# A change to a kernel

A Trainium2 kernel in raw Bass. Each change is traced through the code before it is run; then its result is given, and at the end why.

## The inputs

From the reference program:

~~~python
D_MODEL = 2048
BATCH = 1
SEQ = 256
DEPTH = 1
GLA_HEADS = 4
GLA_HEAD_K = D_MODEL // (2 * GLA_HEADS)
GLA_HEAD_V = D_MODEL // GLA_HEADS
GLA_GATE_RANK = 16
GLA_GATE_NORMALIZER = 16.0
GLA_CHUNK = 64
GLA_QK_W = GLA_HEADS * GLA_HEAD_K
GLA_V_W = GLA_HEADS * GLA_HEAD_V
DSA_HEADS = 16
DSA_HEAD_DIM = D_MODEL // DSA_HEADS
DSA_LATENT = 256
DSA_TOPK = 256
DSA_Q_BLOCK = 128
IDX_HEADS = 16
IDX_DIM = 64
DSA_Q_W = DSA_HEADS * DSA_LATENT
REL_BUCKETS = 32
REL_MAX_DIST = 128
D_FF = 4 * D_MODEL
N_MOD = 6
EPS = 1e-6
IN_SIZES = (GLA_QK_W, GLA_QK_W, GLA_V_W, GLA_GATE_RANK, GLA_V_W,
            DSA_Q_W, DSA_LATENT, IDX_HEADS * IDX_DIM, IDX_DIM, IDX_HEADS,
            D_MODEL, D_MODEL)
N_IN = sum(IN_SIZES)
kernel_name = "hybrid_gla_dsa_gated_parallel"
_drawn_inputs = setup_inputs
def setup_inputs(seed: int = 0) -> dict:
    key = jax.random.key(seed)
    ks = jax.random.split(key, 17)
    f32 = jnp.float32
    D = D_MODEL
    nrm = lambda k, shape, s: jax.random.normal(k, shape, f32) * s
    return {
        "x": nrm(ks[0], (BATCH, SEQ, D), 1.0),
        "c": nrm(ks[1], (BATCH, D), 1.0),
        "w_mod": nrm(ks[2], (DEPTH, D, N_MOD * D), 0.5 * D ** -0.5),
        "b_mod": nrm(ks[3], (DEPTH, N_MOD * D), 0.02),
        "norm1_g": 1.0 + nrm(ks[4], (DEPTH, D), 0.02),
        "w_in": nrm(ks[5], (DEPTH, D, N_IN), D ** -0.5),
        "w_gate_up": nrm(ks[6], (DEPTH, GLA_GATE_RANK, GLA_QK_W), GLA_GATE_RANK ** -0.5),
        "b_gate": nrm(ks[7], (DEPTH, GLA_QK_W), 0.1),
        "gla_norm_g": 1.0 + nrm(ks[8], (DEPTH, GLA_HEAD_V), 0.02),
        "kv_norm_g": 1.0 + nrm(ks[9], (DEPTH, DSA_LATENT), 0.02),
        "w_uv": nrm(ks[10], (DEPTH, DSA_HEADS, DSA_LATENT, DSA_HEAD_DIM), DSA_LATENT ** -0.5),
        "w_out": nrm(ks[11], (DEPTH, D, D), D ** -0.5),
        "norm2_g": 1.0 + nrm(ks[12], (DEPTH, D), 0.02),
        "w_ff1": nrm(ks[13], (DEPTH, D, D_FF), D ** -0.5),
        "w_ff2": nrm(ks[14], (DEPTH, D_FF, D), D_FF ** -0.5),
        "rel_bias": nrm(ks[15], (REL_BUCKETS, DSA_HEADS), 0.5),
        "final_g": 1.0 + nrm(ks[16], (D,), 0.02),
    }
def setup_inputs(seed=0):
    import zlib
    import numpy as np
    out = dict(_drawn_inputs(seed))
    spreads = {}
    factors = {'norm1_g': 8.0,
     'b_gate': 8.0,
     'gla_norm_g': 21.529,
     'kv_norm_g': 46.727,
     'norm2_g': 18.574,
     'rel_bias': 18.617,
     'final_g': 24.891}
    for name, (base, spread) in spreads.items():
        noise = np.random.default_rng([zlib.crc32(name.encode()), seed]).standard_normal(out[name].shape)
        drawn = base * np.exp(spread * noise) if base else spread * noise
        out[name] = __import__('jax').numpy.asarray(drawn.astype(out[name].dtype))
    for name, factor in factors.items():
        out[name] = (out[name] * factor).astype(out[name].dtype)
    return out
~~~

## The kernel

This version passes the check below. Parts that the changes do not touch are left out, as marked.

~~~python
from contextlib import ExitStack
import numpy as np
import concourse.bass as bass
from concourse import mybir
F32 = mybir.dt.float32
F32R = mybir.dt.float32r
U8 = mybir.dt.uint8
ACT = mybir.ActivationFunctionType
ALU = mybir.AluOpType
AX_X = mybir.AxisListType.X
P = 128
D = 2048
S = 256
T = S // P
KT = D // P
W = 512
PIECES = 8
PK = KT // PIECES
# ... lines 19 to 22 left out
H_DSA, LAT, HD = 16, 256, 128
# ... lines 24 to 29 left out
MW = 512
MODS = N_MOD * D // MW
MOD_FIRST = 2 * D // MW
GROUPS = D // W
# ... lines 34 to 44 left out
C_IQ, C_Q, C_K, C_V, C_QL, C_RG, C_GD, C_WO, C_FF = 1, 3, 5, 7, 11, 19, 27, 31, 35
CHUNKS = C_FF + 32
MOD_FROM = 2
JOINT = 0
MOD_ORDER = [n // 2 + (D // MW if n % 2 == 0 else 0) for n in range(MOD_FIRST)]
LEVELS = [1, 2, 4, 8, 16, 32, 64]
PLAN = [(2, 14, 1), (16, 2, 2), (20, 2, 4), (28, 8, 1), (36, 8, 3), (60, 7, 1)]
def group_slot(c):
    return (c - C_FF) % 8
def pa_uses(c):
    sums = int(mod_ends(c))
    if c == 0:
        return GROUPS
    if c == 2:
        return 3
    if 3 <= c <= 11:
        return 1 + sums
    if 12 <= c <= 15:
        return 3 + sums
    if 16 <= c <= 19:
        return 2 + sums
    if 20 <= c <= 27:
        return sums
    if is_gt_stage(c):
        return 1 + sums
    if C_WO < c < C_FF:
        return sums
    if c == C_FF:
        return GROUPS // 2
    if c > C_FF:
        return 1 if 1 <= group_slot(c) <= 4 else 0
    return 0
def pb_uses(c):
    if c == 0:
        return MOD_FIRST
    if c == C_FF:
        return GROUPS // 2
# ... lines 82 to 87 left out
    if c == 8:
        return 2
    if 9 <= c <= 11:
# ... lines 91 to 101 stand in the diff
    return C_GD + 1 <= c <= C_WO
def prefix(f, start=0):
    out = [start]
    for c in range(CHUNKS + 8):
        out.append(out[-1] + f(c))
    return out
SETUP_PA = 1
SETUP_PB = 1
PA_AT, PB_AT = prefix(pa_uses, SETUP_PA), prefix(pb_uses, SETUP_PB)
MOD_AT = prefix(lambda c: mod_ops(c) // PK, MOD_FIRST * PIECES)
FF1_AT = prefix(lambda c: int(c > C_FF and 1 <= group_slot(c) <= 4))
class Pos:
    def __init__(self, first, i=0, stride=0):
        self.first, self.i, self.stride = first, i, stride
        self.n = self.at(range(CHUNKS + 16))
    def at(self, table):
        per = table[self.first + self.stride] - table[self.first]
        return table[self.first] + self.i * per if per else table[self.first]
def run_plan(eng, chunk):
    for first, body, times in PLAN:
# ... lines 122 to 145 left out
def build_layer(nc, x, c, w_mod, b_mod, norm1_g, w_in, w_gate_up, b_gate, gla_norm_g, kv_norm_g,
# ... lines 147 to 162 left out
    with ExitStack() as ctx:
        def sem(name):
            return ctx.enter_context(nc.semaphore(name))
        base = (nc.sbuf_base + 63) // 64 * 64
        KIB = 1024
        at = [base]
# ... lines 169 to 190 left out
        m_sum = place("m_sum", [P, 2, MW])
        r_att = region(6)
        m_sum_b = place("m_sum_b", [P, 2, MW], F32, r_att)
# ... lines 194 to 210 left out
        bias = place("bias", [P, H_DSA, S], F32, r_act + 16 * KIB)
        gate_x = place("gate_x", [P, 8, S], F32, r_act + 16 * KIB)
        gate_e = place("gate_e", [P, 8, S], F32, r_act + 24 * KIB)
# ... lines 214 to 236 left out
        gate1_row = place("gate1_row", [P, D], F32, r_g)
        gate2_row = place("gate2_row", [P, D], F32, r_g + 8 * KIB)
# ... lines 239 to 241 left out
        ones = place("ones", [P, P])
# ... lines 243 to 250 left out
        c_act = place("c_act", [P, KT])
        c_tmp = place("c_tmp", [P, 3, KT])
        iw = place("iw", [P, T, H_IDX])
        st = place("st", [P, 64])
# ... lines 255 to 260 left out
        root, eps = st[:, 28:28 + T], st[:, 36:37]
        ssq_parts = st[:, 40:40 + T * GROUPS].rearrange("p (t j) -> p t j", t=T)
        acc = ctx.enter_context(nc.psum_tensor("acc", [P, 2, T, W], F32))
        pa = ctx.enter_context(nc.psum_tensor("pa", [P, 2, W], F32))
        pb = ctx.enter_context(nc.psum_tensor("pb", [P, 2, W], F32))
        raw_landed = [sem(f"raw_landed{n}") for n in range(RING)]
        hi_ready = sem("hi_ready")
        lo_ready = sem("lo_ready")
        pe_used = sem("pe_used")
        pa_full, pa_read = sem("pa_full"), sem("pa_read")
        pb_full, pb_read = sem("pb_full"), sem("pb_read")
        z_full = sem("z_full")
# ... lines 273 to 278 stand in the diff
        normed_ready = [sem(f"normed_ready{t}") for t in range(T)]
        h_full_ready = sem("h_full_ready")
        x_ssq, root_ready = sem("x_ssq"), sem("root_ready")
        scale_ready = sem("scale_ready")
        h_hi_ready, h_lo_ready = sem("h_hi_ready"), sem("h_lo_ready")
        rows_stored, bias_landed = sem("rows_stored"), sem("bias_landed")
        kv_ssq, misc_ready, kv_chain = sem("kv_ssq"), sem("misc_ready"), sem("kv_chain")
        gate_chain, gate_l_ready = sem("gate_chain"), sem("gate_l_ready")
        decay_ready = sem("decay_ready")
        score_zero, score_steps = sem("score_zero"), sem("score_steps")
        score_masked, topk_steps, mask_ready = sem("score_masked"), sem("topk_steps"), sem("mask_ready")
        wuv_landed = sem("wuv_landed")
        v_ready = sem("v_ready")
        level_diff, level_exp, level_ready = sem("level_diff"), sem("level_exp"), sem("level_ready")
        att_zero = sem("att_zero")
        dsa_steps, prob_ready, inv_ready = sem("dsa_steps"), sem("prob_ready"), sem("inv_ready")
        o_ssq, o_steps = sem("o_ssq"), sem("o_steps")
        gate_steps, merge_steps = sem("gate_steps"), sem("merge_steps")
        split_hi = sem("split_hi")
        diag_ready = sem("diag_ready")
        final_row_landed = sem("final_row_landed")
        x_again = sem("x_again")
        res_steps = sem("res_steps")
        norm_steps = sem("norm_steps")
        square_ready = sem("square_ready")
        out_ready, out_stored = sem("out_ready"), sem("out_stored")
        def raw_count(pos, p):
# ... lines 306 to 311 stand in the diff
            if p + AHEAD < PIECES:
                return pos, p + AHEAD
            return Pos(pos.first + 1, pos.i, pos.stride), p + AHEAD - PIECES
        def width(pos, p=0):
            return MISC if pos.first == JOINT and p % RING < 2 else W
        def h_psum(k, g):
            if k == 0:
                return pa, pa_full, pa_read, PA_AT[0] + g
            if g % 2 == 0:
                return pa, pa_full, pa_read, PA_AT[C_FF] + g // 2
            return pb, pb_full, pb_read, PB_AT[C_FF] + g // 2
        block = ctx.enter_context(nc.Block())
        @block.sync
        def _(sp):
            sp.dma_start(c_act[:, :], c_v).then_inc(c_landed, 16)
            def load_first_mod(n):
                m = MOD_ORDER[n]
                for q in range(PIECES):
                    if n * PIECES + q >= RING:
                        sp.wait_ge(mod_done, (n * PIECES + q - RING + 1) * PK)
                    sp.dma_start(m_raw[:, q % RING, :, :],
                                 w_mod_v[:, q * PK:(q + 1) * PK, m * MW:(m + 1) * MW]).then_inc(
                                     mod_landed[q % RING], 16)
            def load(n, p, view, col, row=0):
                sp.wait_ge(lo_ready, PIECES * n + p - RING + 1)
                k = row + p * PK
                sp.dma_start(w_raw[:, p % RING, :, :], view[:, bass.ds(k, PK), bass.ds(col, W)]).then_inc(
# ... lines 339 to 371 left out
            with sp.Fori(0, FF // D) as g:
                for j in range(D // W):
                    for p in range(PIECES):
                        load(g * 8 + (C_FF + j), p, w_ff1_v, g * D + j * W)
                for j in range(D // W):
                    for p in range(PIECES):
                        load(g * 8 + (C_FF + 4 + j), p, w_ff2_v, j * W, g * KT)
            for j in range(GROUPS):
                cols = slice(j * W, (j + 1) * W)
                sp.wait_ge(out_ready, j + 1)
                sp.dma_start(out_v[:, :, cols], normed[:, :, cols]).then_inc(out_stored, 16)
            sp.wait_ge(out_stored, 16 * GROUPS)
# ... lines 384 to 390 stand in the diff
                [H_DSA, P, KEYS])).then_inc(rows_stored, 16)
            def load_mod(n, q, col):
                pool.wait_ge(mod_done, n * PK + (1 - RING) * PK)
                pool.dma_start(m_raw[:, q % RING, :, :],
                               w_mod_v[:, q * PK:(q + 1) * PK, bass.ds(col, MW)]).then_inc(mod_late[q % RING], 16)
            def load_mods(start, stop):
                for n in range(start, stop):
                    load_mod(n, n % PIECES, n // PIECES * MW)
            def mod_piece(c):
                return MOD_FIRST * PIECES + (c - MOD_FROM) * PIECES // 2
# ... lines 401 to 418 left out
            pool.wait_ge(pa_full, PA_AT[12])
            pool.wait_ge(pb_full, PB_AT[12])
            for half in range(2):
                src = bass.AP(tensor=bias_rows_h, offset=P - 1 + half * 8 * P * KEYS,
                              ap=[[KEYS - 1, P], [P * KEYS, 8], [1, S]])
                pool.dma_start(bias[:, 8 * half:8 * half + 8, :], src).then_inc(bias_landed, 16)
# ... lines 425 to 431 left out
            load_mods(mod_piece(C_WO + 1), MODS * PIECES)
            pool.wait_ge(pb_full, PB_AT[35])
# ... lines 434 to 436 left out
        def _(act):
            def high(pos, p):
                s = p % RING
                act.wait_ge(raw_landed[s], raw_count(pos, p))
                if not (pos.first == JOINT and p < RING):
# ... lines 442 to 447 stand in the diff
                (onehot[:, :], onehot_d), (table[:, :], rel_bias),
                (vec_rows[0:mod_rows, :], b_mod.rearrange("l (a p) -> (l a) p", p=P)),
# ... lines 450 to 452 left out
                (gate_up[:, :], w_gate_up.rearrange("l r n -> (l r) n")),
                (kv_g[:, :], kv_norm_g.to_broadcast([P, LAT])),
# ... lines 455 to 462 stand in the diff
            def part_squares(j):
                cols = slice(j * W, (j + 1) * W)
# ... lines 465 to 467 left out
            def normalise(k):
                take_root(ssq_x, D, norm_steps, NORM_STEPS * k + 1)
                act.wait_ge(norm_steps, NORM_STEPS * (k + 1))
                for g in range(GROUPS):
                    cols = slice(g * W, (g + 1) * W)
                    nc.scalar.activation(normed[:, 1, cols], xs[:, 1, cols], ACT.Copy,
                                         scale=rin_x[:, 1:2]).then_inc(normed_ready[1], 1)
                    if k and g % 2:
                        h_high(k, g // 2)
            def h_high(k, g):
                ps, fulls, frees, use = h_psum(k, g)
                act.wait_ge(fulls, use + 1)
                act.wait_ge(scale_ready, k * GROUPS + g + 1)
                if k or g:
                    act.wait_ge(h_lo_ready, k * GROUPS + g)
# ... lines 483 to 488 left out
                act.wait_ge(h_full_ready, 3 * (k * GROUPS + g + 1))
# ... lines 490 to 492 left out
            def take(pos, func, to=None):
                prev = pos.n - 1
                act.wait_ge(pe_used, PIECES * prev + PIECES)
                if pos.first == C_FF + 1:
                    act.wait_ge(h_lo_ready, 2 * GROUPS)
# ... lines 498 to 510 left out
            def chunk(pos):
                c = pos.first
                for p in range(PIECES):
# ... lines 514 to 521 left out
                    if p == 0 and c == C_FF:
                        part_squares_of(3, 1)
                        normalise(1)
                    at_, q = later(pos, p)
                    if at_.first < CHUNKS:
                        high(at_, q)
                    if c == C_FF and p in (1, 3):
# ... lines 529 to 534 stand in the diff
                            for t in range(T):
                                nc.scalar.activation(junk[:, t, 0:LAT], z[:, t, 0:LAT], ACT.Square,
                                                     accum_out=ssq_kv[:, t:t + 1]).then_inc(kv_ssq, 1)
                            take_root(ssq_kv, LAT, kv_ssq, T)
                        if p == 2:
                            act.wait_ge(pa_full, PA_AT[2] + 1)
                            nc.scalar.activation(kvt[:, :, :].rearrange("p a s -> p (a s)"), pa[:, 0, :], ACT.Copy)
                            nc.scalar.activation(ikt[:, :], pa[:, 1, 0:S], ACT.Copy)
                            nc.scalar.activation(a_t[:, :], pa[0:RANK, 1, S:2 * S], ACT.Copy).then_inc(pa_read, 1)
                        if p == 3:
# ... lines 545 to 562 stand in the diff
                        to = (iqt, qt, kt)[(c - 2) // 2][:, half:half + 4, :]
                        if c == 6:
                            act.wait_ge(score_steps, 4 * H_IDX // 2)
                        ins = copy_pa(to, DK ** -0.5 if c in (4, 5) else 1.0)
                        ins.then_inc(pa_read, 1)
                    if c in (3, 4) and 3 <= p <= 6:
                        k = 4 * (c - 3) + p - 3
                        act.wait_ge(pb_full, PB_AT[3] + k + 1)
                        if k:
                            act.wait_ge(score_steps, 4 * k)
                        ins = nc.scalar.activation(relu[:, :, :], pb[:, :, 0:KEYS], ACT.Relu)
                        ins.then_inc(pb_read, 1)
                    if c in (5, 6) and p in (3, 5):
                        k = 2 * (c - 5) + (p - 3) // 2
                        act.wait_ge(pb_full, PB_AT[5] + k + 1)
                        act.wait_ge(rows_stored, 16)
                        ins = nc.scalar.activation(vals[:, :, k * W:(k + 1) * W], pb[:, :, :], ACT.Copy)
                        ins.then_inc(pb_read, 1)
                    if 8 <= c <= 11 and p in (1, 2):
                        k = 2 * (c - 8) + p - 1
                        act.wait_ge(level_diff, k + 1)
                        nc.scalar.activation(level[k % 2][:, :, :], level[k % 2][:, :, :], ACT.Exp,
                                             scale=1.0 / 16.0).then_inc(level_exp, 1)
                    if 12 <= c <= 19:
                        u = pos.n - 12
                        if p == 1:
                            act.wait_ge(pa_full, pos.at(PA_AT) + 1)
                            ins = copy_pa(q_lat[:, :, :])
                            ins.then_inc(pa_read, 1)
                        if p == 3 and c <= 15:
                            act.wait_ge(pa_full, pos.at(PA_AT) + 2)
# ... lines 594 to 597 left out
                        if p == 4:
                            act.wait_ge(dsa_steps, u * DSA_STEPS + DSA_STEPS)
                            for e in range(2):
                                for t, (a, b) in enumerate(((0, P), (P, KEYS))):
                                    n = 2 * e + t
                                    nc.scalar.activation(logit[:, e, a:b], logit[:, e, a:b], ACT.Exp,
                                                         bias=neg_top[:, 2 * t + e:2 * t + e + 1],
                                                         accum_out=total[:, n:n + 1]).then_inc(prob_ready, 1)
                        last = 2 if c > 15 else 3
                        if p == 6:
                            act.wait_ge(pa_full, pos.at(PA_AT) + last)
                            ins = nc.scalar.activation(prob_t[:, :, :], pa[:, :, 0:KEYS], ACT.Copy)
                            ins.then_inc(pa_read, 1)
                        if p == 7:
                            act.wait_ge(pb_full, pos.at(PB_AT) + 2)
                            act.wait_ge(inv_ready, u + 1)
                            for e in range(2):
                                for t in range(T):
                                    n = 2 * e + t
                                    ins = nc.scalar.activation(y_dsa[:, t, bass.ds((u * 2 + e) * HD, HD)],
# ... lines 618 to 633 stand in the diff
            def part_squares_of(j, k):
                act.wait_ge(res_steps, 2 * (j + 1) + (2 * 16 - 2 * 4) * (k - 1) + (2 * 4 if k > 1 else 0))
                part_squares(j)
            act.wait_ge(x_landed, 16 * T)
# ... lines 638 to 647 stand in the diff
            act.wait_ge(pe_used, 2 * PIECES - 2)
            act.wait_ge(h_lo_ready, GROUPS)
            nc.scalar.activation(z[:, :, 0:MISC], acc[:, 0, :, 0:MISC], ACT.Copy).then_inc(z_full, 1)
# ... lines 651 to 655 left out
        def _(dve):
# ... lines 657 to 662 left out
            def mod_add(count, j, sums=m_sum):
                q = j % PIECES
                r = q % RING
                if j < MOD_FIRST * PIECES:
                    dve.wait_ge(mod_landed[r], 16 * (j // RING + 1))
                else:
                    dve.wait_ge(mod_late[r], count * (16 // RING) + (16 - (MOD_FIRST * PIECES + r) * (16 // RING)))
                for a in range(PK):
                    k = q * PK + a
                    s, b = m_raw[:, r, a, :], sums[:, a, :]
                    if q == 0:
                        ins = nc.vector.tensor_scalar(b, s, c_act[:, k:k + 1], None, ALU.mult)
                    else:
# ... lines 676 to 681 stand in the diff
                                              vec_cols[:, bass.ds(m * MB, MB)], ALU.add)
                ins.then_inc(free, 1)
            def inverse_root(of, to, n, count, step, start):
                mean, y, a = st[:, 30:30 + T], st[:, 32:32 + T], st[:, 34:34 + T]
                nc.vector.tensor_scalar(mean, of, 1.0 / n, EPS, ALU.mult, ALU.add).then_inc(step, 1)
                dve.wait_ge(root_ready, count)
# ... lines 688 to 693 left out
                nc.vector.scalar_tensor_tensor(to, a, 1.5, y, ALU.add, ALU.mult).then_inc(step, 1)
            def norm_root(k):
                dve.wait_ge(x_ssq, T * GROUPS * (k + 1))
                nc.vector.tensor_reduce(ssq_x, ssq_parts, AX_X, ALU.add).then_inc(norm_steps, 1)
                dve.wait_ge(norm_steps, NORM_STEPS * k + 1)
                inverse_root(ssq_x, rin_x, D, ROOT_X[k], norm_steps, NORM_STEPS * k + 1)
                dve.wait_ge(norm_steps, NORM_STEPS * (k + 1))
            def normalise(k, g):
                cols = slice(g * W, (g + 1) * W)
                nc.vector.tensor_scalar(normed[:, 0, cols], xs[:, 0, cols], rin_x[:, 0:1], None,
                                        ALU.mult).then_inc(normed_ready[0], 1)
            def h_low(k, g):
                dve.wait_ge(h_hi_ready, k * GROUPS + g + 1)
                nc.vector.tensor_tensor(h_lo[:, 4 * g:4 * g + 4, :].rearrange("p a s -> p (a s)"),
                                        full[:, :, :].rearrange("p a s -> p (a s)"),
                                        h_hi[:, 4 * g:4 * g + 4, :].rearrange("p a s -> p (a s)").bitcast(F32),
                                        ALU.subtract).then_inc(h_lo_ready, 1)
# ... lines 711 to 715 left out
            def level_start(k):
                e = level[k % 2]
                if k >= 2:
                    dve.wait_ge(*((pa_full, PA_AT[7 + k // 2] + 1) if k % 2 == 0 else
# ... lines 720 to 747 left out
            def chunk(pos):
                c = pos.first
                for p in range(PIECES):
# ... lines 751 to 768 left out
                    if c == 3 and p == 3:
                        dve.wait_ge(gate_l_ready, 1)
                        nc.vector.scalar_tensor_tensor(gate_x[:, :, :], gate_x[:, :, :], 0.0, gate_e[:, :, :],
                                                       ALU.min, ALU.subtract).then_inc(gate_chain, 1)
                    if c == 3 and p == 7:
                        dve.wait_ge(gate_chain, 3)
# ... lines 775 to 780 left out
                    if c in (3, 4) and 3 <= p <= 6:
                        k = 4 * (c - 3) + p - 3
                        dve.wait_ge(pb_read, PB_AT[3] + k + 1)
                        for e in range(2):
                            for t, (a, b) in enumerate(((0, P), (P, KEYS))):
# ... lines 786 to 788 left out
                                nc.vector.scalar_tensor_tensor(
                                    score[:, a:b], relu[:, e, a:b], iw[:, t, 2 * k + e:2 * k + e + 1],
                                    score[:, a:b], ALU.mult, ALU.add).then_inc(score_steps, 1)
                    if c == 5:
                        topk_round(p)
                        if p == 7:
# ... lines 795 to 805 stand in the diff
                        if p == 0:
                            if c == 8:
                                nc.vector.memset(att[:, :, :, :], 0.0).then_inc(att_zero, 1)
                                dve.wait_ge(pa_read, PA_AT[8])
                                dve.wait_ge(decay_ready, 1)
                            level_start(a)
                        if p == 1:
                            level_start(b)
                            if c == 8:
                                level_take(0, pb, pb_read, pb_full, PB_AT[8], lambda: dve.wait_ge(att_zero, 1))
                        if p == 2:
# ... lines 817 to 826 stand in the diff
                                           lambda: dve.wait_ge(pa_read, PA_AT[c] + 1))
                            else:
                                dve.wait_ge(pb_full, use + 1)
                                ins = nc.vector.tensor_copy(att_far[:, :, :].rearrange("p h i -> p (h i)"), pb[:, 0, :])
                                ins.then_inc(pb_read, 1)
                    if 12 <= c <= 19:
                        dsa_side(pos, p)
                    if 20 <= c <= 27:
# ... lines 835 to 847 stand in the diff
                    if c > C_FF and 1 <= group_slot(c) <= 4:
                        j = group_slot(c) - 1
                        if p == 1:
# ... lines 851 to 857 stand in the diff
                ins = nc.vector.tensor_tensor(
                    lo[:, 4 * j:4 * j + 4, :].rearrange("p a s -> p (a s)"),
                    pa[:, :, :].rearrange("p a w -> p (a w)"),
                    hi[:, 4 * j:4 * j + 4, :].rearrange("p a s -> p (a s)").bitcast(F32), ALU.subtract)
                ins.then_inc(pa_read, 1)
            def add_result(pos):
                prev = pos.n - 1
                c = pos.first - 1
                j = c - C_WO if c < C_FF else group_slot(c) - 4
                row = gate1_row if c < C_FF else gate2_row
                dve.wait_ge(pe_used, PIECES * prev + PIECES)
                if c == C_WO:
                    dve.wait_ge(x_again, 16 * T)
                    dve.wait_ge(pb_read, PB_AT[32])
# ... lines 872 to 880 left out
            def misc_side(p):
                if p == 0:
                    dve.wait_ge(z_full, 1)
                    dve.wait_ge(normed_ready[1], GROUPS)
# ... lines 885 to 895 left out
                if p == 4:
                    dve.wait_ge(pa_full, PA_AT[2] + 2)
                    dve.wait_ge(pb_full, PB_AT[2] + 1)
                    for b in range(8):
                        ps = (pa, pb)[b // 4][:, b % 4 // 2, (b % 2) * S:(b % 2 + 1) * S]
# ... lines 901 to 915 left out
            def dsa_side(pos, p):
# ... lines 917 to 939 left out
                if p == 4 and pos.first <= 15:
# ... lines 941 to 949 left out
                    ins.then_inc(pa_read, 1)
# ... lines 951 to 955 left out
            def gate_side(pos, p):
# ... lines 957 to 959 left out
                if p == 0:
                    dve.wait_ge(z_full, pos.at(ZF_AT) + 1)
                    dve.wait_ge(pa_read, PA_AT[16])
# ... lines 963 to 970 left out
            def merge_side(pos, p):
                j = pos.first - 28
                if p == 0:
                    dve.wait_ge(z_full, pos.at(ZF_AT) + 1)
                    if j == 0:
                        dve.wait_ge(pb_read, PB_AT[20])
                        dve.wait_ge(gate_steps, GATE_AT[28])
                    y, cols = y_dsa[:, :, j * W:(j + 1) * W], slice(j * W, (j + 1) * W)
# ... lines 979 to 985 stand in the diff
            dve.wait_ge(act_setup, 1)
            nc.vector.tensor_scalar(c_tmp[:, 1, :], c_tmp[:, 0, :], 1.0, None, ALU.add).then_inc(dve_setup, 1)
            dve.wait_ge(dve_setup, 1)
# ... lines 989 to 994 stand in the diff
            ins.then_inc(pa_read, 1)
# ... lines 996 to 1017 stand in the diff
            run_plan(dve, chunk)
            add_result(Pos(CHUNKS))
            norm_root(2)
            dve.wait_ge(final_row_landed, 16)
            for j in range(GROUPS):
# ... lines 1023 to 1028 left out
        def _(pe):
            def transpose_h(k, g):
                ps, fulls, frees, use = h_psum(k, g)
                pe.wait_ge(frees, use)
                for t in range(T):
                    pe.wait_ge(normed_ready[t], k * GROUPS + g + 1)
                for b in range(4):
                    for t in range(T):
                        n = 4 * g + b
                        ins = nc.tensor.transpose(ps[:, b // 2, (b % 2) * S + t * P:(b % 2) * S + (t + 1) * P],
# ... lines 1039 to 1050 stand in the diff
                for b in range(4):
                    for t in range(T):
                        ins = nc.tensor.transpose(pa[:, b // 2, (b % 2) * S + t * P:(b % 2) * S + (t + 1) * P],
                                                  z[:, t, b * P:(b + 1) * P], ident[:, :])
                ins.then_inc(pa_full, 1)
            def level_product(k):
                ps, frees, fulls, use = ((pa, pa_read, pa_full, PA_AT[8 + k // 2]) if k % 2 == 0 else
                                         (pb, pb_read, pb_full, PB_AT[8 + k // 2] + int(k == 1)))
# ... lines 1059 to 1073 left out
            def diagonal_product():
                pe.wait_ge(pa_read, PA_AT[8])
                pe.wait_ge(pb_read, PB_AT[8])
# ... lines 1077 to 1083 left out
                ins.then_inc(pb_full, 1)
# ... lines 1085 to 1094 left out
            def side(pos, p):
# ... lines 1096 to 1098 left out
                if c == 2 and p == 2:
# ... lines 1100 to 1110 left out
                    ins.then_inc(pa_full, 1)
                if c == 2 and p == 4:
                    pe.wait_ge(pa_read, PA_AT[2] + 1)
                    pe.wait_ge(pb_read, PB_AT[2])
                    for b in range(8):
                        ins = nc.tensor.matmul((pa, pb)[b // 4][:, b % 4 // 2, (b % 2) * S:(b % 2 + 1) * S],
                                               gate_up[:, b * P:(b + 1) * P], a_t[:, :], start=True, stop=True)
                        if b == 3:
                            ins.then_inc(pa_full, 1)
                    ins.then_inc(pb_full, 1)
# ... lines 1121 to 1123 left out
                if c in (3, 4) and 3 <= p <= 6:
                    k = 4 * (c - 3) + p - 3
                    pe.wait_ge(pa_read, PA_AT[c])
                    pe.wait_ge(pb_read, PB_AT[3] + k)
                    for e in range(2):
                        rows_ = slice(e * D_IDX, (e + 1) * D_IDX)
                        nc.tensor.matmul(pb[:, e, 0:P], iqt[rows_, k, 0:P], ikt[rows_, 0:P], start=True, stop=True)
                        ins = nc.tensor.matmul(pb[:, e, P:KEYS], iqt[rows_, k, P:S], ikt[rows_, 0:S],
                                               start=True, stop=True)
                    ins.then_inc(pb_full, 1)
                if c in (5, 6) and p in (3, 5):
                    k = 2 * (c - 5) + (p - 3) // 2
                    pe.wait_ge(wuv_landed, 32)
                    pe.wait_ge(pb_read, PB_AT[5] + k)
                    for t in range(T):
                        for a in range(2):
                            ins = nc.tensor.matmul(pb[:, t, :], kvt[:, a, t * P:(t + 1) * P],
                                                   wuv[:, a, 4 * k:4 * k + 4, :].rearrange("p h d -> p (h d)"),
# ... lines 1142 to 1169 stand in the diff
                c = pos.first
                u = pos.n - 12
                if p == 1:
                    pe.wait_ge(z_full, pos.at(ZF_AT) + 1)
                    transpose_z(pos)
                if p == 2:
                    pe.wait_ge(pa_read, pos.at(PA_AT) + 1)
                    pe.wait_ge(pb_read, pos.at(PB_AT))
# ... lines 1178 to 1182 left out
                    ins.then_inc(pb_full, 1)
                if p == 3 and c <= 15:
# ... lines 1185 to 1187 left out
                    pe.wait_ge(pb_read, PB_AT[12])
                    pe.wait_ge(pa_read, PA_AT[c] + 1)
                    nc.tensor.matmul(pa[:, 0, :], att[:, g, 0, :], v[:, 0, cols], start=True, stop=True)
                    nc.tensor.matmul(pa[:, 1, :], att_far[:, g, :], v[:, 0, cols], start=True, stop=False)
                    nc.tensor.matmul(pa[:, 1, :], att[:, g, 1, :], v[:, 1, cols], start=False,
                                     stop=True).then_inc(pa_full, 1)
                if p == 6:
                    pe.wait_ge(prob_ready, (u + 1) * 4)
                    pe.wait_ge(pa_read, pos.at(PA_AT) + (2 if c <= 15 else 1))
# ... lines 1197 to 1200 left out
                    ins.then_inc(pa_full, 1)
                if p == 7:
                    pe.wait_ge(pa_read, pos.at(PA_AT) + (3 if c <= 15 else 2))
                    pe.wait_ge(pb_read, pos.at(PB_AT) + 1)
# ... lines 1205 to 1214 left out
            def chunk(pos):
# ... lines 1216 to 1225 left out
                for p in range(PIECES):
# ... lines 1227 to 1229 left out
                    pe.wait_ge(lo_ready, PIECES * pos.n + (p + 1))
                    if c == C_FF:
                        pe.wait_ge(h_lo_ready, GROUPS + p // 2 + 1)
                    if C_WO <= c < C_FF and p % 2 == 0:
                        pe.wait_ge(pa_read, PA_AT[C_GD + 1 + p // 2] + 1)
                    if c >= C_FF and group_slot(c) == 4 and p % 2 == 0:
                        pe.wait_ge(pa_read, pos.at(PA_AT) + (p // 2 - 2))
                    products(c, p, p % RING, W, hi, lo)
            def products(c, p, s, n, hi, lo):
                for a in range(PK):
                    k = p * PK + a
                    for t in range(T):
# ... lines 1242 to 1245 left out
                        ins = nc.tensor.matmul(to, x_lo, w_hi[:, s, a, 0:n], start=False, stop=(k == KT - 1))
                ins.then_inc(pe_used, 1)
            pe.wait_ge(consts_landed, 16 * 11)
            nc.tensor.transpose(pa[:, 0, 0:P], vec_rows[:, :], ident[:, :])
            nc.tensor.transpose(pa[:, 1, 0:8], gate_rows[:, :], ident[0:8, 0:8]).then_inc(pa_full, 1)
            nc.tensor.matmul(pb[0:H_DSA, 0, 0:KEYS], table[:, :], onehot[:, :], start=True, stop=True).then_inc(pb_full, 1)
            pe.wait_ge(ones_ready, 1)
# ... lines 1253 to 1259 stand in the diff
                    products(s // 2, 2 * g + s % 2, s, width(Pos(JOINT), s), h_hi, h_lo)
            run_plan(pe, chunk)
DSA_STEPS = 6
RES_AT = prefix(lambda c: int(C_WO < c <= C_FF or (c > C_FF and group_slot(c) in (0, 5, 6, 7)) ))
SPLIT_AT = prefix(lambda c: int(C_GD < c <= C_WO or (c > C_FF and 1 <= group_slot(c) <= 4)))
# ... lines 1265 to 1267 left out
ZF_AT = prefix(lambda c: int(c == 0 or 2 <= c <= 7 or 12 <= c <= C_WO or (c > C_FF and 1 <= group_slot(c) <= 4)))
# ... lines 1269 to 1290 left out
~~~

## The check

Each version is built for the chip and then run in the instruction-level simulator with its race detector on. The run must end, and the outputs must be finite and agree with the reference within bounds. A version can fail by a data race, a semaphore race, a deadlock, NaN or inf, wrong values, a read of memory that it has not written, or a refusal by the build. The simulator fills memory that was never written with NaN and refuses most reads of bytes that still belong to an earlier tile.

## Change 1, to the kernel above

~~~diff
--- before.py
+++ after.py
@@ -91,11 +91,13 @@
         return 1
     if 12 <= c <= 19:
         return 2
-    if c in (29, 34):
+    if c in (30, 34):
         return 4
     return 0
 def mod_ops(c):
     return KT // 2 if MOD_FROM <= c < MOD_FROM + 2 * (MODS - MOD_FIRST) else 0
+def mod_slots(c):
+    return (4, 5, 6, 6) if 8 <= c <= 11 else (0, 1, 2, 3)
 def mod_ends(c):
     return mod_ops(c) > 0 and c % 2 == 1
 def is_gt_stage(c):
@@ -273,6 +275,7 @@
         mod_landed = [sem(f"mod_landed{n}") for n in range(RING)]
         mod_late = [sem(f"mod_late{n}") for n in range(RING)]
         mod_done = sem("mod_done")
+        mod_merged = sem("mod_merged")
         x_landed, c_landed, consts_landed = sem("x_landed"), sem("c_landed"), sem("consts_landed")
         ones_ready = sem("ones_ready")
         act_setup, dve_setup = sem("act_setup"), sem("dve_setup")
@@ -306,6 +309,9 @@
             if pos.first == JOINT:
                 return (48 if p % RING < 2 else 16) * (p // RING + 1)
             return (192 if p % RING < 2 else 64) + 16 * (2 * (pos.n - 2) + p // RING + 1)
+        def mod_of(pos):
+            m = MOD_AT[pos.first] // PIECES
+            return pos.i + m if pos.stride else m
         def piece_no(pos, p):
             return p if pos.first == JOINT else PIECES * pos.n + p
         def later(pos, p):
@@ -384,7 +390,7 @@
             sp.wait_ge(rows_stored, 16)
         @block.gpsimd
         def _(pool):
-            pool.wait_ge(pa_full, PA_AT[1])
+            pool.wait_ge(h_lo_ready, GROUPS)
             for a in range(2):
                 pool.dma_start(wuv[:, a, :, :], w_uv_v[:, a, :, :]).then_inc(wuv_landed, 16)
             pool.dma_start(bias_rows, rows[:, :].rearrange("h (a j) -> h a j", a=1).to_broadcast(
@@ -442,6 +448,8 @@
                     act.wait_ge(pe_used, piece_no(pos, p - RING + 1))
                 n = width(pos, p)
                 nc.scalar.activation(w_hi[:, s, :, 0:n], w_raw[:, s, :, 0:n], ACT.Copy).then_inc(hi_ready, 1)
+            act.wait_ge(c_landed, 16)
+            nc.scalar.activation(c_tmp[:, 0, :], c_act[:, :], ACT.Exp, scale=-1.0).then_inc(act_setup, 1)
             mod_rows, g_rows = N_MOD * KT, KT
             for to, of in (
                 (ident[:, :], ident_d), (masks[:, :, :].rearrange("p a b -> p (a b)"), masks_d),
@@ -455,8 +463,6 @@
                 (gla_g[:, :], gla_norm_g.to_broadcast([P, DV])),
             ):
                 act.dma_start(to, of).then_inc(consts_landed, 16)
-            act.wait_ge(c_landed, 16)
-            nc.scalar.activation(c_tmp[:, 0, :], c_act[:, :], ACT.Exp, scale=-1.0).then_inc(act_setup, 1)
             def take_root(of, n, ready, count):
                 act.wait_ge(ready, count)
                 nc.scalar.activation(root, of, ACT.Sqrt, bias=eps, scale=1.0 / n).then_inc(root_ready, 1)
@@ -529,6 +535,8 @@
                         h_high(1, 2 + p // 2)
                     if p == 2 and (C_WO + 1 <= c < C_FF or c > CHUNKS - 4):
                         part_squares_of(c - C_WO - 1 if c < C_FF else c - CHUNKS + 3, 1 + int(c > C_FF))
+                    if p == 7 and c in (C_FF - 1, CHUNKS - 1):
+                        nc.scalar.activation(st[:, 37:38], eps, ACT.Sqrt)
                     if c == 2:
                         if p == 0:
                             act.wait_ge(z_full, 1)
@@ -545,18 +553,17 @@
                             act.wait_ge(kv_chain, ROOT_STEPS + T)
                             act.wait_ge(misc_ready, 1)
                             nc.scalar.activation(z[:, :, :], acc[:, 1, :, :], ACT.Copy).then_inc(z_full, 1)
-                    if c == 3 and p in (1, 2, 3):
-                        if p == 1:
-                            act.wait_ge(pb_read, PB_AT[2] + 1)
-                            nc.scalar.activation(gate_e[:, :, :], gate_x[:, :, :], ACT.Abs).then_inc(gate_chain, 1)
-                        if p == 2:
-                            act.wait_ge(gate_chain, 1)
-                            nc.scalar.activation(gate_e[:, :, :], gate_e[:, :, :], ACT.Exp,
-                                                 scale=-1.0).then_inc(gate_chain, 1)
-                        if p == 3:
-                            act.wait_ge(gate_chain, 2)
-                            nc.scalar.activation(gate_e[:, :, :], gate_e[:, :, :], ACT.Ln,
-                                                 bias=1.0).then_inc(gate_l_ready, 1)
+                    if c == 2 and p == 6:
+                        act.wait_ge(pb_read, PB_AT[2] + 1)
+                        nc.scalar.activation(gate_e[:, :, :], gate_x[:, :, :], ACT.Abs).then_inc(gate_chain, 1)
+                    if c == 2 and p == 7:
+                        act.wait_ge(gate_chain, 1)
+                        nc.scalar.activation(gate_e[:, :, :], gate_e[:, :, :], ACT.Exp,
+                                             scale=-1.0).then_inc(gate_chain, 1)
+                    if c == 3 and p == 1:
+                        act.wait_ge(gate_chain, 2)
+                        nc.scalar.activation(gate_e[:, :, :], gate_e[:, :, :], ACT.Ln,
+                                             bias=1.0).then_inc(gate_l_ready, 1)
                     if 2 <= c <= 7 and p == (5 if c == 2 else 2):
                         act.wait_ge(pa_full, pos.at(PA_AT) + (3 if c == 2 else 1))
                         half = 4 * (c % 2)
@@ -618,16 +625,16 @@
                                                                pb[:, 0, n * P:(n + 1) * P], ACT.Copy,
                                                                scale=inv_total[:, n:n + 1])
                             ins.then_inc(pb_read, 1)
-                    if is_gt_stage(c) and p == 3:
+                    if is_gt_stage(c) and p == 4:
                         j = c - 28
                         act.wait_ge(pa_full, pos.at(PA_AT) + 1)
                         copy_pa(m_hi[:, 4 * j:4 * j + 4, :]).then_inc(split_hi, 1)
-                    if c in (29, 34) and 2 <= p <= 5:
+                    if c in (30, 34) and 2 <= p <= 5:
                         act.wait_ge(pb_full, pos.at(PB_AT) + p - 1)
-                        row = gate1_row if c == 29 else gate2_row
+                        row = gate1_row if c == 30 else gate2_row
                         ins = nc.scalar.activation(row[:, (p - 2) * W:(p - 1) * W], pb[:, 0, :], ACT.Copy)
                         ins.then_inc(pb_read, 1)
-                    if c > C_FF and 1 <= group_slot(c) <= 4 and p == 3:
+                    if c > C_FF and 1 <= group_slot(c) <= 4 and p == 4:
                         j = group_slot(c) - 1
                         act.wait_ge(pa_full, pos.at(PA_AT) + 1)
                         copy_pa(u_hi[:, 4 * j:4 * j + 4, :]).then_inc(split_hi, 1)
@@ -638,10 +645,11 @@
             act.wait_ge(ones_ready, 1)
             for j in range(GROUPS):
                 part_squares(j)
-            normalise(0)
             for g in range(GROUPS):
                 for s in range(RING):
                     high(Pos(JOINT), g * RING + s)
+                if g == 0:
+                    normalise(0)
                 h_high(0, g)
             high(Pos(2), 0)
             high(Pos(2), 1)
@@ -676,6 +684,9 @@
                         dve.wait_ge(mod_done, count * PK + (a - 1))
                         ins = nc.vector.scalar_tensor_tensor(b, s, c_act[:, k:k + 1], b, ALU.mult, ALU.add)
                     ins.then_inc(mod_done, 1)
+            def mod_merge(count, sums=m_sum):
+                dve.wait_ge(mod_done, count)
+                nc.vector.tensor_tensor(sums[:, 0, :], sums[:, 0, :], sums[:, 1, :], ALU.add).then_inc(mod_merged, 1)
             def mod_take(m, ps, full_, free, use):
                 dve.wait_ge(full_, use + 1)
                 ins = nc.vector.tensor_tensor(mod_cols[:, bass.ds(m * MB, MB)], ps[:, 0, 0:MB],
@@ -795,11 +806,13 @@
                             dve.wait_ge(topk_steps, 4 * (TOPK // 8))
                             nc.vector.tensor_scalar(mask[:, :], left[1][:, :], BETWEEN, NEG, ALU.is_gt,
                                                     ALU.mult).then_inc(topk_steps, 1)
-                    if mod_ops(c) and p < PIECES // 2:
-                        mod_add(pos.at(MOD_AT) + p, MOD_AT[c] + p)
+                    for n in range(4):
+                        if mod_ops(c) and mod_slots(c)[n] == p:
+                            mod_add(pos.at(MOD_AT) + n, MOD_AT[c] + n)
+                            if mod_ends(c) and n == 3:
+                                mod_merge((pos.at(MOD_AT) + 4) * PK)
                     if mod_ends(c) and p == 7:
-                        m = MOD_AT[c] // PIECES
-                        mod_take(pos.i + m if pos.stride else m, pa, pa_full, pa_read,
+                        mod_take(mod_of(pos), pa, pa_full, pa_read,
                                  pos.at(PA_AT) + pa_uses(c) - 1)
                     if 8 <= c <= 11:
                         a, b = 2 * (c - 8), 2 * (c - 8) + 1
@@ -817,10 +830,10 @@
                             level_scale(a)
                         if p == 3:
                             level_scale(b)
-                        if p == 4:
+                        if p == 6:
                             level_take(1 + a, pa, pa_read, pa_full, PA_AT[c],
                                        lambda: dve.wait_ge(pb_read, PB_AT[c] + int(c == 8)))
-                        if p == 6:
+                        if p == 7:
                             use = PB_AT[c] + int(c == 8)
                             if c < 11:
                                 level_take(1 + b, pb, pb_read, pb_full, use,
@@ -835,13 +848,13 @@
                         gate_side(pos, p)
                     if is_gt_stage(c):
                         merge_side(pos, p)
-                    if c in (29, 34) and 1 <= p <= 4:
+                    if c in (30, 34) and 1 <= p <= 4:
                         r = 4 * int(c == 34) + p - 1
                         if r:
-                            dve.wait_ge(pb_full, PB_AT[29] + r)
-                        dve.wait_ge(pa_read, PA_AT[12 if c == 29 else 34])
+                            dve.wait_ge(pb_full, PB_AT[30] + r)
+                        dve.wait_ge(pa_read, PA_AT[12 if c == 30 else 34])
                         for b in range(4):
-                            n = (2 if c == 29 else 5) * KT + 4 * (p - 1) + b
+                            n = (2 if c == 30 else 5) * KT + 4 * (p - 1) + b
                             ins = nc.vector.tensor_scalar(diag[:, b, :], ident[:, :], mod_cols[:, n:n + 1], None,
                                                           ALU.mult)
                         ins.then_inc(diag_ready, 1)
@@ -851,7 +864,7 @@
                             dve.wait_ge(z_full, pos.at(ZF_AT) + 1)
                             nc.vector.tensor_tensor(z[:, :, :], z[:, :, :], z[:, :, :], ALU.mult).then_inc(
                                 square_ready, 1)
-                        if p == 3:
+                        if p == 4:
                             split_low(pos, u_hi, u_lo, j)
             def split_low(pos, hi, lo, j):
                 dve.wait_ge(split_hi, pos.at(SPLIT_AT) + 1)
@@ -979,7 +992,7 @@
                     nc.vector.tensor_tensor(y, y, z[:, :, :], ALU.mult).then_inc(merge_steps, 1)
                     dve.wait_ge(merge_steps, 2 * j + 1)
                     nc.vector.tensor_tensor(z[:, :, :], v[:, :, cols], y, ALU.add).then_inc(merge_steps, 1)
-                if p == 3:
+                if p == 4:
                     split_low(pos, m_hi, m_lo, j)
             nc.vector.memset(eps, EPS)
             nc.vector.memset(ones[:, :], 1.0).then_inc(ones_ready, 1)
@@ -989,6 +1002,14 @@
             nc.vector.reciprocal(c_tmp[:, 2, :], c_tmp[:, 1, :]).then_inc(dve_setup, 1)
             dve.wait_ge(dve_setup, 2)
             nc.vector.tensor_tensor(c_act[:, :], c_act[:, :], c_tmp[:, 2, :], ALU.mult).then_inc(dve_setup, 1)
+            dve.wait_ge(dve_setup, 3)
+            def first_mods(n, start, stop):
+                sums = (m_sum_b, m_sum)[n % 2]
+                for q in range(start, stop):
+                    mod_add(n * PIECES + q, n * PIECES + q, sums)
+                if stop == PIECES:
+                    mod_merge((n + 1) * KT, sums)
+            first_mods(0, 0, PIECES)
             dve.wait_ge(pa_full, 1)
             nc.vector.tensor_copy(vec_cols[:, :], pa[:, 0, 0:P])
             ins = nc.vector.tensor_copy(gate_cols[:, :], pa[:, 1, 0:8])
@@ -996,22 +1017,24 @@
             dve.wait_ge(pb_full, 1)
             ins = nc.vector.tensor_copy(rows[:, :], pb[0:H_DSA, 0, 0:KEYS])
             ins.then_inc(pb_read, 1)
-            dve.wait_ge(dve_setup, 3)
-            dve.wait_ge(pa_read, 1)
             for g in range(GROUPS):
-                for n in (2 * g, 2 * g + 1):
-                    for q in range(PIECES):
-                        mod_add(n * PIECES + q, n * PIECES + q, (m_sum_b, m_sum)[n % 2])
-                        if n == 1 and q == 4:
-                            norm_root(0)
-                            for j in range(GROUPS):
-                                normalise(0, j)
-                mod_take(MOD_ORDER[2 * g], pb, pb_full, pb_read, PB_AT[0] + 2 * g)
+                if g:
+                    first_mods(2 * g, 3, PIECES)
                 for s in range(RING):
+                    first_mods(2 * g + 1, 2 * s, 2 * s + 2)
+                    if g == 0 and s == 1:
+                        norm_root(0)
+                        for j in range(GROUPS):
+                            normalise(0, j)
                     low(Pos(JOINT), g * RING + s)
+                    if s == 1:
+                        dve.wait_ge(pa_read, 1)
+                        mod_take(MOD_ORDER[2 * g], pb, pb_full, pb_read, PB_AT[0] + 2 * g)
                 mod_take(MOD_ORDER[2 * g + 1], pb, pb_full, pb_read, PB_AT[0] + 2 * g + 1)
                 dve.wait_ge(pb_read, PB_AT[0] + 2 * g + 2)
                 h_scales(0, g, g).then_inc(scale_ready, 1)
+                if g < GROUPS - 1:
+                    first_mods(2 * g + 2, 0, 3)
                 h_low(0, g)
             for p in range(AHEAD):
                 low(Pos(2), p)
@@ -1039,12 +1062,11 @@
                                                   normed[:, t, n * P:(n + 1) * P], ident[:, :])
                 ins.then_inc(fulls, 1)
             def sum_mod(count, ps, full_, free, use, sums=m_sum):
-                pe.wait_ge(mod_done, count)
+                pe.wait_ge(mod_merged, count)
                 pe.wait_ge(free, use)
                 for b in range(MB):
-                    for a in range(2):
-                        ins = nc.tensor.matmul(ps[:, 0, b:b + 1], sums[:, a, b * P:(b + 1) * P], ones[:, 0:1],
-                                               start=(a == 0), stop=(a == 1))
+                    ins = nc.tensor.matmul(ps[:, 0, b:b + 1], sums[:, 0, b * P:(b + 1) * P], ones[:, 0:1],
+                                           start=True, stop=True)
                 ins.then_inc(full_, 1)
             def transpose_z(pos, used=0):
                 pe.wait_ge(pa_read, pos.at(PA_AT) + used)
@@ -1142,28 +1164,28 @@
                                                    start=(a == 0), stop=(a == 1))
                     ins.then_inc(pb_full, 1)
                 if mod_ends(c) and p == 7:
-                    sum_mod(pos.at(MOD_AT) * PK + KT // 2, pa, pa_full, pa_read, pos.at(PA_AT) + pa_uses(c) - 1)
+                    sum_mod(mod_of(pos) + 1, pa, pa_full, pa_read, pos.at(PA_AT) + pa_uses(c) - 1)
                 if 8 <= c <= 11:
                     if c == 8 and p == 1:
                         diagonal_product()
-                    if p == 4:
+                    if p == 5:
                         level_product(2 * (c - 8))
-                    if p == 5:
+                    if p == 6:
                         level_product(2 * (c - 8) + 1)
                 if 12 <= c <= 19:
                     dsa(pos, p)
-                if is_gt_stage(c) and p == 2:
+                if is_gt_stage(c) and p == 3:
                     pe.wait_ge(merge_steps, 2 * (c - 28) + 2)
                     transpose_z(pos)
-                if c in (29, 34) and 2 <= p <= 5:
+                if c in (30, 34) and 2 <= p <= 5:
                     r = 4 * int(c == 34) + p - 2
                     pe.wait_ge(diag_ready, r + 1)
-                    pe.wait_ge(pb_read, PB_AT[29] + r)
+                    pe.wait_ge(pb_read, PB_AT[30] + r)
                     for b in range(4):
                         ins = nc.tensor.matmul(pb[:, 0, b * P:(b + 1) * P], ones[:, :], diag[:, b, :],
                                                start=True, stop=True)
                     ins.then_inc(pb_full, 1)
-                if c > C_FF and 1 <= group_slot(c) <= 4 and p == 2:
+                if c > C_FF and 1 <= group_slot(c) <= 4 and p == 3:
                     pe.wait_ge(square_ready, pos.at(FF1_AT) + 1)
                     transpose_z(pos)
             def dsa(pos, p):
@@ -1253,7 +1275,7 @@
             for g in range(GROUPS):
                 transpose_h(0, g)
                 for n in (2 * g, 2 * g + 1):
-                    sum_mod((n + 1) * KT, pb, pb_full, pb_read, PB_AT[0] + n, (m_sum_b, m_sum)[n % 2])
+                    sum_mod(n + 1, pb, pb_full, pb_read, PB_AT[0] + n, (m_sum_b, m_sum)[n % 2])
                 for s in range(RING):
                     pe.wait_ge(lo_ready, g * RING + s + 1)
                     pe.wait_ge(h_lo_ready, g + 1)
~~~

### Trace

1. The hunks in order.
   - Tables: the four `pb` uses move from c=29 to c=30; new `mod_slots`, `mod_merged`, `mod_of`.
   - Pool: the wait before the `wuv` and `bias_rows` DMAs becomes `h_lo_ready >= GROUPS`.
   - ACT setup: `c_tmp` Exp moves ahead of the constant DMAs.
   - ACT: dummy Sqrt into `st[:,37:38]` at c=34 and 66; gate Abs/Exp/Ln move to (2,6), (2,7), (3,1); split copies move to p=4; row copies move to c=30; `normalise(0)` moves behind the first four `high`.
   - DVE: `mod_merge` folds `sums[:,1]` into `sums[:,0]`; adds at slots 4,5,6,6 for c=8..11; level takes at p=6,7; `diag` at c=30; `split_low` at p=4; the joint phase is interleaved by `first_mods`.
   - PE: `sum_mod` waits on `mod_merged` and does one matmul per b; level products at p=5,6; z transposes at p=3; row matmuls at c=30.

2. Merge counts. MOD_FIRST=8, PIECES=8, PK=2, so MOD_AT[2]=64 and each chunk adds 8//2=4. First phase: `mod_merge((n + 1) * KT, sums)` waits for 16, 32, up to 128, and `sum_mod(n + 1, ...)` waits for merges 1..8. At c=3, MOD_AT=68: the merge waits (68+4)*2=144, and `mod_of`=68//8=8, so PE waits for merge 9. In the (16,2,2) loop, c=17 gives MOD_AT=124, m=15, plus pos.i: merges 16 and 17. c=33 ends at mod 23, merge 24. Every count has a producer.

3. Can the next mod overwrite a sum that PE still reads? `q == 0` writes without its own wait. n=2 goes to `m_sum_b` only after `mod_take` of n=0, whose `dve.wait_ge(full_, use + 1)` follows PE's last matmul. n=3 uses `m_sum` after the take of n=1. Later chunks take at odd p=7 before the next even chunk's add. The merge reads both halves after `dve.wait_ge(mod_done, count)`; `sums[:,1]` is rewritten only after PE finished, which itself came after the merge. Both halves are protected.

4. Accumulation waits with partial groups: g=0 ends with pieces 16,17,18, and g=1 starts at 19. `count * PK + (a - 1)` for j=19, a=0 is 37; a=0 of piece 18 makes 37. Slots 4,5,6,6 at c=8..11 keep the same order, the two adds at p=6 waiting through `mod_done`. Piece order stays monotone.

5. Joint phase handshakes, g=0. DVE does mod 0, then the `pa_full`/`pb_full` setup copies, which need only PE's setup work. s=0: pieces 8,9, then `low` piece 0, which needs ACT's high. ACT does high 0..3 with no PE wait since `p < RING`, then `normalise(0)`. s=1: pieces 10,11, then `norm_root(0)`; ACT's root follows its four highs, which do not need DVE's root. Then normed, transposes, `sum_mod(1)`, and the s=1 take. That take needs merge 1, already issued. PE's `sum_mod(2)` needs merge 2 at s=3, before the second take. Among the three compute engines there is no cycle.

6. Does SP close one? Mod piece 8+q waits `(n * PIECES + q - RING + 1) * PK`: q=6 needs 22, that is piece 10. DVE adds piece 10 only after `low` 0, which needs raw piece 0. If all of mod 1 were issued before the raw pieces of g=0, SP would wait for ever. The calls stand in lines 339 to 371, left out. If raw pieces go out ahead of mod 2g+1, nothing blocks. The printed lines do not decide this, so it remains a risk, not a finding.

7. Later groups: g=1 `high` waits `pe_used` of g=0's products; these need `h_lo_ready` 1, issued before g=1 starts. `first_mods(2g+2,0,3)` before `h_low` needs pieces whose ring slots are released by completed adds. Last trip g=3 skips it and ends with mod 7. The loop is consistent apart from step 6.

8. Pool: `rows` is copied by DVE ahead of `h_low`; DVE is strict FIFO per the Trainium skill's TensorE page, and the source's increment on `pb_read` is followed by a self-wait at a larger count, `pb_read, PB_AT[0] + 2 * g + 2`, before `scale_ready` and `h_low`. So four `h_lo_ready` counts include landed `rows`, and they are later than the last h transpose.

9. `c_act` is used by adds earlier than before: `dve.wait_ge(dve_setup, 3)` moved with it. `vec_cols` is needed first in `mod_take`; `dve.wait_ge(pa_read, 1)` stands before it. PE's `ones` comes after `ones_ready`.

10. Gate: DVE fills `gate_x` at c=2 p=4. ACT p=6 waits `PB_AT[2] + 1`, p=7 waits chain 1, c=3 p=1 waits chain 2, and DVE at c=3 p=3 waits `gate_l_ready`. ACT has already issued its p=6 high, while DVE's p=4 work needs only PE's p=4 side and ACT's p=2 copy. No cycle. Whether another tenant of `r_act + 24 KiB` is live at (2,6) is in left-out lines.

11. Levels, c=9. PE p=5 fills `pa`, DVE takes it at p=6; PE p=6 fills `pb`; PE p=7 `sum_mod` waits `PA_AT + 1`, given at DVE p=6, and for the merge at DVE p=6. DVE p=7 takes the mod first, then `pb`, already full. The lambda of take b waits `PA_AT[c] + 1`, ordering `att` writes. At c=8 the diagonal product uses the first `pb` use, accounted by `int(c == 8)`. At c=11 the far copy waits `use + 1`, and PE at c=12 waits `pb_read`.

12. Splits at p=4: c=31, p=6 products wait `PA_AT[31] + 1`, given by `split_low` at p=4, whose transpose PE issues at p=3. FF slot 4, p=6 waits +1 likewise. Neither inverts order.

13. Rows: PB_AT[30] equals the value before c=30's four uses; r=0..3, then c=34 with r=4..7 matches PB_AT[34]=PB_AT[30]+4. The reader waits `PB_AT[32]`, past c=30. Mod 8..11 feeding gate1 finish by c=9; mod 20..23 finish by c=33.

14. Sqrt on `eps`: written before `ones_ready`, which ACT awaited. Column 37 is outside root 28:30, scratch 30:36, eps and 40:48; other names in `st` are left out. An SBUF fp32 column is legal for ACT.

15. Weighing: no printed line yields a race or a wrong count. The riskiest new waits are the interleaved `low` calls against SP's load order in step 6; for the new data access, PE's read of `sums[:,0]`, `pe.wait_ge(mod_merged, count)` closes it. ACT now does its four highs before `normalise(0)`, which fits raw pieces arriving early. The forecast is a pass, with a deadlock as the chief alternative.

Verdict before the run: it passes the check (chance of passing: 69 in 100).

### Result

The version passed the check.

## Why change 1 passed

A near version read memory that it had not written, or went out of bounds:

~~~text
RuntimeError: Attempt to read data for sbuf tensor mod_cols_112 (id: 69) accessed memory that's uninitialized
~~~

From that version to this one:

~~~diff
--- before.py
+++ after.py
@@ -855,5 +855,5 @@
                         dve.wait_ge(pa_read, PA_AT[12 if c == 30 else 34])
                         for b in range(4):
-                            n = (2 if c == 29 else 5) * KT + 4 * (p - 1) + b
+                            n = (2 if c == 30 else 5) * KT + 4 * (p - 1) + b
                             ins = nc.vector.tensor_scalar(diag[:, b, :], ident[:, :], mod_cols[:, n:n + 1], None,
                                                           ALU.mult)
~~~

The easiest break is the move of the gate-row work from chunk 29 to chunk 30: several literals must change together, among them the selector `n = (2 if c == 30 else 5) * KT + 4 * (p - 1) + b`.

With it, chunk 30 reads `mod_cols` columns 32 to 47. These belong to mods 8 to 11, taken at p=7 of chunks 3, 5, 7 and 9. The wait `dve.wait_ge(pa_read, PA_AT[12 if c == 30 else 34])` covers those takes. Chunk 34 reads columns 80 to 95, mods 20 to 23, taken in chunks 27, 29, 31 and 33.

In the near version the block ran at chunk 30 but the selector still tested 29, so chunk 30 chose columns 80 to 95 as well. Mods 20 and 21 were there. Mod 22, columns 88 to 91, is taken only at chunk 31, so p=3 of chunk 30 is likely the first bad read. The message names `mod_cols` as uninitialized, and the selector is the only line that differs.

The deciding rule, that a column must be written before it is read, is in the message; the columns and chunks come from the code. The message gives no column.

On a chip. No chip run of this version is shown, and a pass in the simulator leaves that open.

The trace in hindsight. Step 13 decided the place: "Mod 8..11 feeding gate1 finish by c=9; mod 20..23 finish by c=33" recounts correctly. It assumed the column choice, though, and never quoted the selector whose stale literal broke the near version. Step 6 rested on the left-out SP order; its count holds, since q=6 needs (8+6-4+1)*2 = 22, and the passing run settles that the order does not block. Steps 10 and 14 left doubts about `r_act` tenants and other names in `st`; the pass shows no fault there in the simulator.

To carry over. When a stage moves to another chunk number, check every test of the old number inside its body, and for each column index it then selects find the chunk that writes that column.
